# A change to a kernel

A Trainium2 kernel in raw Bass. Each change is traced through the code before it is run; then its result is given, and at the end why.

## The inputs

From the reference program:

~~~python
D_MODEL = 1024
BATCH = 1
SEQ = 512
DEPTH = 2
CHUNK = 64
Q_BLOCK = 128
N_MIXERS = 3
D_FF = 2816
EPS = 1e-6
A_HEADS = 8
A_KV_HEADS = 2
A_GROUP = A_HEADS // A_KV_HEADS
A_HEAD_DIM = 128
IDX_HEADS = 8
IDX_DIM = 64
TOPK_MAX = 256
A_SIZES = (A_HEADS * A_HEAD_DIM, A_KV_HEADS * A_HEAD_DIM, A_KV_HEADS * A_HEAD_DIM, IDX_HEADS * IDX_DIM, IDX_DIM, IDX_HEADS)
B_HEADS = 8
B_HEAD_DIM = 128
B_SIZES = (B_HEADS * B_HEAD_DIM, B_HEADS * B_HEAD_DIM, B_HEADS * B_HEAD_DIM, B_HEADS, B_HEADS * B_HEAD_DIM)
C_HEADS = 4
C_KEY_DIM = D_MODEL // 2
C_VAL_DIM = D_MODEL
C_HK = C_KEY_DIM // C_HEADS
C_HV = C_VAL_DIM // C_HEADS
C_GATE_RANK = 16
C_GATE_TAU = 16.0
C_SIZES = (C_KEY_DIM, C_KEY_DIM, C_VAL_DIM, C_VAL_DIM, C_GATE_RANK)
N_A = len(range(0, DEPTH, N_MIXERS))
N_B = len(range(1, DEPTH, N_MIXERS))
N_C = len(range(2, DEPTH, N_MIXERS))
kernel_name = "hybrid_dsa_fox_gla_macaron_adaln"
_drawn_inputs = setup_inputs
def setup_inputs(seed: int = 0) -> dict:
    key = jax.random.key(seed)
    ks = jax.random.split(key, 24)
    nrm = lambda k, shape, s: jax.random.normal(k, shape, jnp.float32) * s
    D = D_MODEL
    return {
        "x": nrm(ks[0], (BATCH, SEQ, D), 1.0),
        "c": nrm(ks[1], (BATCH, D), 1.0),
        "mod_w": nrm(ks[2], (DEPTH, D, 9 * D), 0.5 * D ** -0.5),
        "mod_b": nrm(ks[3], (DEPTH, 9 * D), 0.02),
        "ffn1_w_gu": nrm(ks[4], (DEPTH, D, 2 * D_FF), D ** -0.5),
        "ffn1_w_down": nrm(ks[5], (DEPTH, D_FF, D), D_FF ** -0.5),
        "ffn2_w_gu": nrm(ks[6], (DEPTH, D, 2 * D_FF), D ** -0.5),
        "ffn2_w_down": nrm(ks[7], (DEPTH, D_FF, D), D_FF ** -0.5),
        "post_gain": 1.0 + nrm(ks[8], (DEPTH, D), 0.02),
        "dsa_w_in": nrm(ks[9], (N_A, D, sum(A_SIZES)), D ** -0.5),
        "dsa_q_gain": 1.0 + nrm(ks[10], (N_A, A_HEAD_DIM), 0.02),
        "dsa_k_gain": 1.0 + nrm(ks[11], (N_A, A_HEAD_DIM), 0.02),
        "dsa_w_out": nrm(ks[12], (N_A, A_HEADS * A_HEAD_DIM, D), (A_HEADS * A_HEAD_DIM) ** -0.5),
        "fox_w_in": nrm(ks[13], (N_B, D, sum(B_SIZES)), D ** -0.5),
        "fox_f_bias": jax.random.uniform(ks[14], (N_B, B_HEADS), jnp.float32, 1.0, 4.0),
        "fox_q_gain": 1.0 + nrm(ks[15], (N_B, B_HEAD_DIM), 0.02),
        "fox_k_gain": 1.0 + nrm(ks[16], (N_B, B_HEAD_DIM), 0.02),
        "fox_w_out": nrm(ks[17], (N_B, B_HEADS * B_HEAD_DIM, D), (B_HEADS * B_HEAD_DIM) ** -0.5),
        "gla_w_in": nrm(ks[18], (N_C, D, sum(C_SIZES)), D ** -0.5),
        "gla_w_gate_up": nrm(ks[19], (N_C, C_GATE_RANK, C_KEY_DIM), C_GATE_RANK ** -0.5),
        "gla_b_gate": nrm(ks[20], (N_C, C_KEY_DIM), 0.1),
        "gla_o_gain": 1.0 + nrm(ks[21], (N_C, C_HV), 0.02),
        "gla_w_out": nrm(ks[22], (N_C, C_VAL_DIM, D), C_VAL_DIM ** -0.5),
    }
def setup_inputs(seed=0):
    import zlib
    import numpy as np
    out = dict(_drawn_inputs(seed))
    spreads = {}
    factors = {'dsa_q_gain': 8.0, 'dsa_k_gain': 8.0, 'fox_q_gain': 21.596, 'fox_k_gain': 8.0}
    for name, (base, spread) in spreads.items():
        noise = np.random.default_rng([zlib.crc32(name.encode()), seed]).standard_normal(out[name].shape)
        drawn = base * np.exp(spread * noise) if base else spread * noise
        out[name] = __import__('jax').numpy.asarray(drawn.astype(out[name].dtype))
    for name, factor in factors.items():
        out[name] = (out[name] * factor).astype(out[name].dtype)
    return out
~~~

## The kernel

This version passes the check below. Parts that the changes do not touch are left out, as marked.

~~~python
from contextlib import ExitStack
import concourse.bass as bass
from concourse import mybir
from concourse.alu_op_type import AluOpType as ALU
F32 = mybir.dt.float32
F32R = mybir.dt.float32r
BF16 = mybir.dt.bfloat16
ACT = mybir.ActivationFunctionType
P = 128
D = 1024
SEQ = 512
KT = D // P
NB = SEQ // P
D_FF = 2816
FF_TILES = D_FF // P
THIRDS = [(0, 8), (8, 8), (16, FF_TILES - 16)]
EPS = 1e-6
HEADS = 8
# ... lines 19 to 24 left out
EARLY = 6
# ... lines 26 to 29 left out
RING = 4
# ... lines 31 to 38 left out
KEYS = 1280
# ... lines 40 to 50 left out
AHEAD_ST = [1, 1, 2, 2, 3, 3, 5, 5, 6, 6]
AHEAD_OF = [range(0, 4), range(4, 6), range(6, 10), range(0)]
FFN_TILES = [MOD_FIRST, MOD_FIRST + 48, MOD_FIRST + 96, 2 * MOD_COLS]
def third_units(f, t):
    base = FFN_BASE[f] + sum(2 * THIRDS[u][1] + KT for u in range(t))
    return base, base + 2 * THIRDS[t][1]
HALF = SEQ // 2
WHOLE = KT // 2
LAST_DOWN = third_units(3, 2)[1]
def up_tiles(f, t, pair):
# ... lines 61 to 63 left out
    first = FFN_TILES[f] + per_third * t + 2 * pair
    return range(first, first + 2)
def down_tiles(f, t, d):
    if f >= 2 or t == 2:
# ... lines 68 to 73 stand in the diff
    return 3 * min(J, HEADS) + NB * max(J - HEADS, 0)
def build(nc, xt, cvec, columns, mod_t, w_units, out):
    ctx = ExitStack()
    with ctx:
        def sb(name, shape, dt=F32):
            return ctx.enter_context(nc.sbuf_tensor(name, shape, dt))
        def sem(name):
            return ctx.enter_context(nc.semaphore(name))
        wraw = sb("wraw", [P, RING, KT, P])
        whi = sb("whi", [P, RING, KT, P], F32R)
        wlo = sb("wlo", [P, RING, KT, P], F32R)
        xT = sb("xT", [P, KT, SEQ])
        h_hi = sb("h_hi", [P, KT, SEQ], F32R)
        h_lo = sb("h_lo", [P, KT, SEQ], F32R)
        hid_hi = sb("hid_hi", [P, KT, SEQ], F32R)
        hid_lo = sb("hid_lo", [P, KT, SEQ], F32R)
        mod_tile = sb("mod_tile", [P, D])
        cond = sb("cond", [P, D])
        act_tmp = sb("act_tmp", [P, 2, SEQ])
        dve_tmp = sb("dve_tmp", [P, 2, SEQ])
        sq = sb("sq", [P, 2, SEQ])
        ssum = sb("ssum", [P, SEQ])
# ... lines 96 to 114 left out
        rowsum = sb("rowsum", [P, 4, NB])
        rowinv = sb("rowinv", [P, 4, NB])
# ... lines 117 to 127 stand in the diff
            return arena[:, at:at + n]
        mod_slot = [piece(D * n, D) for n in range(6)] + [mod_tile[:, :], act_tmp.rearrange("p a n -> p (a n)")]
        ring_slot = [mod_tile[:, :]] + [piece(n * D, D) for n in (2, 3, 4)]
# ... lines 131 to 154 left out
        fox_qk = piece(0, 2 * SEQ).rearrange("p (t n) -> p t n", t=2)
        fox_vT = piece(1024, SEQ)
        fox_sig = piece(1536, 2 * SEQ).rearrange("p (t n) -> p t n", t=2)
        fox_nb = piece(2560, 2 * SEQ).rearrange("p (t n) -> p t n", t=2)
# ... lines 159 to 164 stand in the diff
            return ap.rearrange("q (p b) -> q b p", b=NB)
        low = [ctx.enter_context(nc.psum_tensor(f"bank{i}", [P, SEQ], F32)) for i in range(4)]
        middle = ctx.enter_context(nc.psum_tensor("bank45", [P, 2, SEQ], F32))
        high = [ctx.enter_context(nc.psum_tensor(f"bank{i}", [P, SEQ], F32)) for i in (6, 7)]
        bank = [b[:, :] for b in low] + [middle[:, n, :] for n in range(2)] + [b[:, :] for b in high]
# ... lines 170 to 175 left out
        FOX_S_BANK, FOX_VB, FOX_OUT = (4, 5, 6, 2), 3, (0, 1, 4, 3, 0, 1, 4, 3)
# ... lines 177 to 184 left out
        raw_in = [sem(f"raw_in{s}") for s in range(RING)]
        hi_ready, lo_ready, unit_done, evicted = sem("hi_ready"), sem("lo_ready"), sem("unit_done"), sem("evicted")
# ... lines 187 to 196 left out
        normed, h_rounded, h_ready = sem("normed"), sem("h_rounded"), sem("h_ready")
        act_out, hid_rounded, hid_ready = sem("act_out"), sem("hid_rounded"), sem("hid_ready")
# ... lines 199 to 204 left out
        shift_summed = sem("shift_summed")
        linked = sem("linked")
        iq_rounded, ik_rounded, ik_split = sem("iq_rounded"), sem("ik_rounded"), sem("ik_split")
        iw_ready = sem("iw_ready")
        ik_spread, iw_turned, dots_done, relu_ready, relu_used = (
            sem("ik_spread"), sem("iw_turned"), sem("dots_done"), sem("relu_ready"), sem("relu_used"))
        qk_sq, qk_stat, k_ready = sem("qk_sq"), sem("qk_stat"), sem("k_ready")
        root_out, root_in, cum_out = sem("root_out"), sem("root_in"), sem("cum_out")
        nb_in = [sem("nb_in0"), sem("nb_in1")]
        v_turned, v_rounded, v_ready = sem("v_turned"), sem("v_rounded"), sem("v_ready")
        q_rounded, q_split, qk_normed, qk_rounded = sem("q_rounded"), sem("q_split"), sem("qk_normed"), sem("qk_rounded")
        s_done, masked, negmax_ready, exp_done, p_ready = (
            sem("s_done"), sem("masked"), sem("negmax_ready"), sem("exp_done"), sem("p_ready"))
        p_turned, pt_rounded, pt_ready = sem("p_turned"), sem("pt_rounded"), sem("pt_ready")
        inverted, pv_done, gated = sem("inverted"), sem("pv_done"), sem("gated")
        fox_turned, fox_rounded, fox_split = sem("fox_turned"), sem("fox_rounded"), sem("fox_split")
        fz_ready, ls_ready, cum_ready = sem("fz_ready"), sem("ls_ready"), sem("cum_ready")
# ... lines 222 to 227 stand in the diff
        def ahead_first(a):
# ... lines 229 to 238 left out
        def tokens(h):
            return slice(0, SEQ) if h is None else slice(h * HALF, (h + 1) * HALF)
        def adds(d, h):
            return 7 * (SUMS_BEFORE[7] - 1) + d + (3 if h else 0)
        @block.sync
# ... lines 244 to 250 stand in the diff
                    sp.wait_ge(mod_done, t - MOD_SLOTS + 1)
                sp.dma_start(tile_slot(t), mod_t[first_tile(t), :, :]).then_inc(first_in[t % MOD_SLOTS], 16)
            def load_ahead(a):
                sp.dma_start(ahead[a % 2], w_units[AHEAD_UNITS[a], :, :]).then_inc(ahead_in[a % 2], 16)
            for k in range(KT):
                sp.dma_start(xT[:, k, :], xt[k, :, :]).then_inc(x_in[k], 16)
# ... lines 257 to 266 left out
            for f in range(4):
                for t, (f0, k) in enumerate(THIRDS):
                    up, down = third_units(f, t)
# ... lines 270 to 288 left out
            for h in range(2):
                for d in range(0, KT, 1 + h):
                    sp.wait_ge(posted, KT * (h + 1) + d + 1)
                    sp.dma_start(out[d, :, h * HALF:(h + 1) * HALF], xT[:, d, h * HALF:(h + 1) * HALF]).then_inc(stored, 16)
            sp.wait_ge(stored, 32 * KT)
        @block.gpsimd
        def _(pool):
# ... lines 296 to 303 left out
                               pattern=[[-1, P]], channel_multiplier=1).then_inc(const_ready, 1)
# ... lines 305 to 315 stand in the diff
                pool.tensor_tensor(wlo[:, s, :, :], wraw[:, s, :, :], whi[:, s, :, :].bitcast(F32), ALU.subtract)\
                    .then_inc(lo_ready, 1)
            for k in range(KT):
# ... lines 319 to 322 left out
                pool.tensor_tensor(h_lo[:, k, :], sq[:, k % 2, :], h_hi[:, k, :].bitcast(F32), ALU.subtract)\
# ... lines 324 to 330 stand in the diff
            def lo(n):
                pool.wait_ge(hi_ready, n + 1)
                pool.wait_ge(lo_ready, n)
                pool.tensor_tensor(wlo[:, n % RING, :, :], wraw[:, n % RING, :, :],
# ... lines 335 to 341 stand in the diff
            pool.wait_ge(root_out, 16)
# ... lines 343 to 345 left out
            for j in range(HEADS):
                if j == 3:
                    for g in range(KV_HEADS):
                        pool.wait_ge(qk_rounded, g + 1)
# ... lines 350 to 361 stand in the diff
                pool.wait_ge(inverted, j + 1)
                pool.wait_ge(p_ready, NB)
# ... lines 364 to 385 stand in the diff
                pool.wait_ge(root_out, 16 * (j + 2))
# ... lines 387 to 389 left out
                if j == 0:
                    pool.wait_ge(cum_ready, 1)
                    pool.dma_start(cum_rows[:, :], cum[0:HEADS, :]).then_inc(cum_out, 16)
                    pool.wait_ge(cum_out, 16)
# ... lines 394 to 400 stand in the diff
        ROOTS_BEFORE = list(range(8))
        LAST_UNIT = {st: down + KT + 3 for st, down in (
            (1, third_units(0, 2)[1]), (2, DSA_BASE + 17), (3, third_units(1, 2)[1]), (5, third_units(2, 2)[1]),
            (6, FOX_BASE + 33), (7, third_units(3, 2)[1]))}
        @block.scalar
        def _(act):
            def hi(s, i=0):
                if s >= UNITS:
# ... lines 409 to 416 stand in the diff
                    act.wait_ge(first_added, k - 2)
                act.activation(ssum[:, :] if k == 0 else sq[:, k % 2, :], xT[:, k, :], ACT.Square).then_inc(sq_ready, 1)
            def square(st, d):
                if d == 0:
                    act.wait_ge(stat_done, SUMS_BEFORE[st])
                    act.activation(ssum[:, :], xT[:, 0, :], ACT.Square).then_inc(sq_ready, 1)
                else:
                    if d >= 3:
                        act.wait_ge(ssum_added, 7 * (SUMS_BEFORE[st] - 1) + d - 2)
                    act.activation(sq[:, d % 2, :], xT[:, d, :], ACT.Square).then_inc(sq_ready, 1)
            def round_h(st, s):
                v, sh, _ = modulation(st)
                for k in range(KT):
                    if k == 1:
                        act.wait_ge(normed, KT * v + 2)
                        act.activation(ssum[:, :], bank[RB], ACT.Copy).then_inc(rb_kept, 1)
# ... lines 433 to 443 left out
            def first_h(k):
                act.wait_ge(normed, k + 1)
                if k >= 2:
                    act.wait_ge(h_ready, k - 1)
# ... lines 448 to 450 left out
                act.activation(h_hi[:, k, :], sq[:, k % 2, :], ACT.Copy).then_inc(h_rounded, 1)
            def ffn(f, st):
                for t, (f0, k) in enumerate(THIRDS):
                    up, down = third_units(f, t)
                    gate_first = t == 2
                    def up_body(up, i, h0, early=False):
                        for q in range(2):
                            s = up + 2 * q
                            if early and q == 0:
                                act.wait_ge(evicted, s + 1)
                                act.activation(act_tmp[:, 0, :], sq[:, 0, :], ACT.Silu, bias=shift_at(FFN_ST[f], 0),
                                               scale=1.0).then_inc(act_out, 1)
                                act.wait_ge(early_gated, f)
# ... lines 464 to 470 stand in the diff
                            if gate_first:
# ... lines 472 to 483 stand in the diff
                            up_body(up + 4, i, 2)
                    else:
                        with act.Fori(0, k // 2) as i:
                            up_body(up, i, 0)
# ... lines 488 to 493 left out
            def gain_square(d):
                if d >= 3:
                    act.wait_ge(gsum_added, d - 2)
                dst = gain_sum if d == 0 else gain_sq[:, d % 2, :]
                act.activation(dst, xT[:, d, :], ACT.Square, scale=gains[:, d:d + 1]).then_inc(gsq_ready, 1)
# ... lines 499 to 524 left out
            def down_stats(down, st):
                if st not in NORM:
                    last_stats(down)
                    return
                for d in range(KT):
                    act.wait_ge(evicted, down + d + 1)
                    square(st, d)
                    if st == 3:
                        gain_square(d)
                    v, _, column = modulation(st)
                    if d == 0:
                        act.wait_ge(shift_ready, v)
                    act.activation(h_hi[:, d, :], xT[:, d, :], ACT.Copy, scale=column[:, d:d + 1])\
                        .then_inc(early_rounded, 1)
                    hi(down + d + 4)
# ... lines 540 to 725 left out
        def _(dve):
# ... lines 727 to 729 left out
                ins.then_inc(linked, 1)
                dve.wait_ge(linked, links[0])
# ... lines 732 to 740 stand in the diff
                    dve.wait_ge(first_in[t % MOD_SLOTS], 16 * (t // MOD_SLOTS + 1))
# ... lines 742 to 744 left out
                src = tile_slot(t)
# ... lines 746 to 749 left out
            def add_sq(st, d):
                if 1 <= d:
# ... lines 752 to 754 left out
                    dve.tensor_tensor(ssum[:, :], ssum[:, :], sq[:, d % 2, :], ALU.add).then_inc(ssum_added, 1)
# ... lines 756 to 774 left out
            def last_roots(h):
# ... lines 776 to 778 left out
                dve.tensor_scalar(v, bank[OB][:, at], 1.0 / D, EPS, ALU.mult, ALU.add).then_inc(var_ready, 1)
# ... lines 780 to 786 left out
                dve.tensor_tensor(root[:, 0, 1, at], y, root[:, 0, 0, at].bitcast(F32), ALU.subtract)\
                    .then_inc(root_ready, 1)
# ... lines 789 to 795 stand in the diff
                    at = tokens(h)
# ... lines 797 to 799 left out
                    dve.tensor_tensor(ssum[:, at], ssum[:, at], sq[:, d % 2, at], ALU.add).then_inc(ssum_added, 1)
# ... lines 801 to 841 left out
            def prepare(st):
                v, base, _ = modulation(st)
# ... lines 844 to 849 left out
            def shift_sum(a):
                _, base, _ = modulation(AHEAD_ST[a])
                src = ahead[a % 2].rearrange("p (k n) -> p k n", k=KT)
# ... lines 853 to 857 left out
            def early_lower(st, d):
                v, _, column = modulation(st)
# ... lines 860 to 880 left out
            def norm(st, s, take_early, late=False):
# ... lines 882 to 912 left out
                dve.wait_ge(h_ready, KT * (v + 1))
            def make_gate(layer, which):
                base = MOD_COLS * layer + 3 * KT * which + 2 * KT
# ... lines 916 to 922 stand in the diff
                                         op0=ALU.mult, op1=ALU.add).then_inc(evicted, 1)
            def add_gain(d):
                if d >= 1:
# ... lines 926 to 928 left out
                    dve.tensor_tensor(gain_sum, gain_sum, gain_sq[:, d % 2, :], ALU.add).then_inc(gsum_added, 1)
            def down_stats(down, st, g):
                for d in range(KT):
                    add_x(down + d, d, 0, g, OUT_BANK[st][d] if st in OUT_BANK else None)
                    if d == 0:
                        prepare(st)
                    add_sq(st, d - 1)
                    if st == 3:
                        add_gain(d - 1)
                    if 1 <= d < KT - 1:
                        lo(down + d + 3)
                        early_lower(st, d - 1)
                add_sq(st, KT - 1)
                if st == 3:
                    add_gain(KT - 1)
                early_lower(st, KT - 2)
                early_lower(st, KT - 1)
# ... lines 946 to 948 left out
            def ffn(f, st):
                for t, (f0, k) in enumerate(THIRDS):
                    up, down = third_units(f, t)
                    tile0 = HID_BASE[("ffn", f)] + f0
# ... lines 953 to 958 stand in the diff
                            dve.scalar_tensor_tensor(out=dve_tmp[:, 0, :], in0=sq[:, 1, :], scalar=shift_at(FFN_ST[f], 1),
                                                     in1=act_tmp[:, 0, :], op0=ALU.add, op1=ALU.mult)\
                                .then_inc(early_gated, 1)
# ... lines 962 to 973 stand in the diff
                            for a in AHEAD_OF[f]:
# ... lines 975 to 986 left out
                        make_gate(f // 2, 2 * (f % 2))
# ... lines 988 to 994 stand in the diff
                        last_down(down, gate)
                    else:
                        down_stats(down, st, gate)
# ... lines 998 to 1282 left out
        def _(pe):
# ... lines 1284 to 1287 left out
            def with_lo(dst, s, k, lo_, last):
                return pe.matmul(dst, whi[:, s % RING, k, :], lo_, start=False, stop=last)
            def keep_warm(n):
# ... lines 1291 to 1297 stand in the diff
                    if ready is not None:
                        pe.wait_ge(hid_rounded, ready + k + 1)
                    with_hi(dst, s, k, A_hi[:, k, :], k == 0)
                    if ready is not None:
                        pe.wait_ge(hid_ready, ready + k + 1)
                    ins = with_lo(dst, s, k, A_lo[:, k, :], k == K - 1)
                ins.then_inc(unit_done, 1)
            def begin(s, free):
                pe.wait_ge(lo_ready, s + 1)
                pe.wait_ge(evicted, free)
            def section(s, dst, k0, k1, A_hi, A_lo, hid=None, v=None):
                for k in range(k0, k1):
                    if v is not None:
                        pe.wait_ge(h_ready, KT * v + k + 1)
                    if hid is not None:
                        pe.wait_ge(hid_rounded, hid + k + 1)
                    with_hi(dst, s, k, A_hi[:, k, :], k == 0)
                    if hid is not None:
                        pe.wait_ge(hid_ready, hid + k + 1)
                    ins = with_lo(dst, s, k, A_lo[:, k, :], k == KT - 1)
# ... lines 1318 to 1324 stand in the diff
                    if v is not None:
                        pe.wait_ge(h_rounded, KT * v + k + 1)
                    for q in range(2):
                        with_hi(bank[banks[q]][:, :], s + q, k, h_hi[:, k, :], k == 0)
                    if v is not None:
                        pe.wait_ge(h_ready, KT * v + k + 1)
# ... lines 1331 to 1336 stand in the diff
                        column = root[:, j % 2, part, at + b:at + b + 1].broadcast_to([P, P])
                        ins = pe.matmul(dst[:, b * P:(b + 1) * P], column, ident_r[:, :], start=(part == 0),
# ... lines 1339 to 1354 left out
            def shift_columns(st):
                first = AHEAD_ST.index(st)
                n = 2 if st == 3 else 4
                pe.wait_ge(shift_summed, first + n)
                for u in range(n):
                    pe.matmul(bank[SHIFT_BANK][:, u:u + 1], wsum[:, u, :], ones[:, 0:1], start=(u == 0), stop=True,
                              skip_group_check=True)
# ... lines 1362 to 1389 left out
            def ffn(f, st=None):
                v = NORM[st][0] if f else None
                for t, (f0, k) in enumerate(THIRDS):
                    up, down = third_units(f, t)
                    def up_body(up, i, first):
                        for q in range(2):
                            s = up + 2 * q
                            if first and q == 0:
# ... lines 1398 to 1404 stand in the diff
                            up_body(up, 0, True)
                        with pe.Fori(0, k // 2 - 1) as i:
                            up_body(up + 4, i, False)
                    else:
                        with pe.Fori(0, k // 2) as i:
                            up_body(up, i, False)
                    tile0 = HID_BASE[("ffn", f)] + f0
                    def down_body(i, q0, n):
# ... lines 1413 to 1419 stand in the diff
                        last_down(down, k, tile0)
                    else:
                        down_body(0, 0, KT)
            def last_down(down, K, tile0):
# ... lines 1424 to 1433 left out
                def last_spread(h):
# ... lines 1435 to 1439 left out
                                            start=(part == 0), stop=(part == 1))
# ... lines 1441 to 1447 stand in the diff
                            pe.wait_ge(hid_rounded, tile0 + k + 1)
                        with_hi(bank[s % 4][:, at], s, k, hid_hi[:, k, at], k == 0)
                        if d == 0:
                            pe.wait_ge(hid_ready, tile0 + k + 1)
# ... lines 1452 to 1454 left out
                    ins.then_inc(unit_done, 1)
# ... lines 1456 to 1494 left out
            def first_units():
# ... lines 1496 to 1504 left out
                for k in range(KT):
                    last = part(0, k)
# ... lines 1507 to 1679 left out
            def fox_score(j):
                pe.wait_ge(k_ready, 4 + 2 * j)
                pe.wait_ge(scaled, NB * j)
                for b in range(NB):
                    w = (b + 1) * P
                    dst = bank[FOX_S_BANK[b]]
# ... lines 1686 to 1738 left out
HID_BASE = {("ffn", 0): 0, "dsa": 22, ("ffn", 1): 30, ("ffn", 2): 52, "fox": 74, ("ffn", 3): 82}
# ... lines 1740 to 1792 left out
~~~

## The check

Each version is built for the chip and then run in the instruction-level simulator with its race detector on. The run must end, and the outputs must be finite and agree with the reference within bounds. A version can fail by a data race, a semaphore race, a deadlock, NaN or inf, wrong values, a read of memory that it has not written, or a refusal by the build. The simulator fills memory that was never written with NaN and refuses most reads of bytes that still belong to an earlier tile. The race detector takes semaphore waits and drains, with what follows from them, as order. Queue order serves between TensorE's matmuls and transposes, except in the row-tile case below; on another engine it does not order a compute instruction's write after an earlier compute instruction's read, whatever the distance. It also counts as data races, when nothing orders them, two engines on one PSUM bank and 32-partition quadrant, reads included; two matmuls from different row tiles of one tiling mode into one bank and quadrant; and two Pool instructions in which different Q7 cores both read or both write the same 16 partitions, the cores being counted from each operand's start partition. A wait on an engine's compute instruction covers its earlier compute instructions. Most reads of SBUF or PSUM bytes last written under another tensor's name are refused, padding included.

## Change 1, to the kernel above

~~~diff
--- before.py
+++ after.py
@@ -68,6 +68,33 @@
         return range(0)
     first = FFN_TILES[f] + 24 * t + 16 + d
     return range(first, first + 1)
+SUM_FFN = (3,)
+PLAIN_PAIRS = 4
+SUM_PAIRS = [third_units(f, t)[0] + 2 * n for f in SUM_FFN for t in range(3)
+             for n in range(0 if t else PLAIN_PAIRS, THIRDS[t][1])]
+PRODUCTS = 7
+def job(s):
+    return s + (PRODUCTS - 2) * sum(a < s for a in SUM_PAIRS)
+def summed(s):
+    return s in SUM_PAIRS or s - 1 in SUM_PAIRS
+def part_of(s, p):
+    return (third_start(s) + p // 2) % RING, 4 * (p % 2)
+def third_start(s):
+    return max(third_units(f, t)[0] for f in range(4) for t in range(3) if third_units(f, t)[0] <= s)
+def split_free(s):
+    if not summed(s - RING):
+        return job(s - RING) + 1
+    last = max(a for a in SUM_PAIRS if a < s)
+    return job(last) + min(2 * (s - last - 2) + 2, PRODUCTS)
+def part_free(s, p):
+    if s - 2 in SUM_PAIRS:
+        return job(s - 2) + p + 1
+    return job(s - RING + p // 2) + 1
+def raw_free(s):
+    a = s - RING
+    if not summed(a):
+        return job(a) + 1
+    return job(a) + PRODUCTS - 1 if a in SUM_PAIRS else job(a - 1) + PRODUCTS
 def dot_at(m):
     return m % 3 + 1, 2 * (m // 6) + m % 2
 def turned_before(J):
@@ -117,11 +144,14 @@
         iw = sb("iw", [P, NB * 8])
         top8 = sb("top8", [P, 8])
         deviation = sb("deviation", [P, NB])
-        qk = sb("qk", [P, 4, SEQ], F32R)
-        pt_hi = sb("pt_hi", [P, KEYS], F32R)
-        pt_lo = sb("pt_lo", [P, KEYS], F32R)
-        v_hi = sb("v_hi", [P, 2, NB, P], F32R)
-        v_lo = sb("v_lo", [P, 2, NB, P], F32R)
+        mix = sb("mix", [P, 4 * SEQ + 2 * KEYS + 4 * NB * P], F32R)
+        def mixed(at, n):
+            return mix[:, at:at + n]
+        qk = mixed(0, 4 * SEQ).rearrange("p (t n) -> p t n", t=4)
+        pt_hi, pt_lo = mixed(4 * SEQ, KEYS), mixed(4 * SEQ + KEYS, KEYS)
+        v_hi, v_lo = (mixed(4 * SEQ + 2 * KEYS + n * 2 * NB * P, 2 * NB * P)
+                      .rearrange("p (g b n) -> p g b n", g=2, b=NB) for n in range(2))
+        t_hi, t_lo = ([mixed(D * (3 * n + m), D).rearrange("p (k n) -> p k n", k=4) for m in range(3)] for n in range(2))
         ARENA = 6400
         arena = sb("arena", [P, ARENA])
         def piece(at, n):
@@ -159,6 +189,32 @@
         fox_S = [piece(3584, KEYS), piece(4864, KEYS)]
         cum = piece(4864, SEQ)
         fox_kb, dsa_kb = sq[:, 1, :], pt_lo[:, 0:KV_HEADS * SEQ].bitcast(F32)
+        hsum = piece(0, KT * SEQ).rearrange("p (k n) -> p k n", k=KT)
+        wcomb = piece(KT * SEQ, 4 * SEQ).rearrange("p (w k n) -> p w k n", w=4, k=4)
+        x_keep = (sq[:, 0, 0:HALF], piece(KT * SEQ + 4 * SEQ, HALF))
+        u2, u3, z_keep = sq[:, 0, HALF:SEQ], sq[:, 1, 0:HALF], sq[:, 1, HALF:SEQ]
+        ups = ssum[:, :]
+        first, second = slice(0, HALF), slice(HALF, SEQ)
+        low_k, high_k = slice(0, 4), slice(4, KT)
+        T_SUMS = ((hsum[:, low_k, first], t_hi[0], t_lo[0]), (hsum[:, low_k, second], t_hi[2], t_lo[2]),
+                  (hsum[:, high_k, second], t_hi[1], t_lo[1]),
+                  (hsum[:, high_k, first], h_hi[:, low_k, second], h_lo[:, low_k, second]))
+        MOVING = ((h_hi[:, low_k, first], h_lo[:, low_k, first]), (t_hi[1], t_lo[1]), (t_hi[0], t_lo[0]),
+                  (h_hi[:, high_k, first], h_lo[:, high_k, first]), (t_hi[2], t_lo[2]),
+                  (h_hi[:, high_k, second], h_lo[:, high_k, second]),
+                  (h_hi[:, low_k, second], h_lo[:, low_k, second]))
+        MOVING_SUM = (0, 3, 1, 0, 2, 0, 4)
+        def sum_banks(s):
+            return bank[s % 4][:, first], bank[(s + 1) % 4][:, first], bank[4 + s % 4 // 2][:, first]
+        def weight_part(s, p):
+            if p in (0, 3):
+                return wraw[:, s % RING, 4 * (p // 3):4 * (p // 3) + 4, :]
+            if p == 6:
+                return wraw[:, (s + 1) % RING, high_k, :]
+            return wcomb[:, (0, 1, 0, 0, 2, 3)[p], :, :]
+        def split_part(tile, s, p):
+            ring, k = part_of(s, p)
+            return tile[:, ring, k:k + 4, :]
         def by_block(ap):
             return ap.rearrange("q (b p) -> q b p", b=NB)
         def from_row(ap):
@@ -222,6 +278,9 @@
         scaled = sem("scaled")
         gsq_ready, gsum_added = sem("gsq_ready"), sem("gsum_added")
         stored, deviation_ready = sem("stored"), sem("deviation_ready")
+        h_summed, t_summed, t_rounded, t_split = sem("h_summed"), sem("t_summed"), sem("t_rounded"), sem("t_split")
+        w_combined, x_kept, z_kept = sem("w_combined"), sem("x_kept"), sem("z_kept")
+        u2_ready, u3_ready, c12_ready, ups_ready = sem("u2_ready"), sem("u3_ready"), sem("c12_ready"), sem("ups_ready")
         k_roots = nc.dram_tensor("k_roots", (HEADS + KV_HEADS, SEQ), F32).ap()
         cum_rows = nc.dram_tensor("cum_rows", (HEADS, SEQ), F32).ap()
         block = ctx.enter_context(nc.Block())
@@ -244,7 +303,7 @@
         def _(sp):
             def load(s, k=KT):
                 if s >= RING:
-                    sp.wait_ge(lo_ready, s - RING + 1)
+                    sp.wait_ge(lo_ready, raw_free(s))
                 sp.dma_start(wraw[:, s % RING, 0:k, :], w_units[s, :, 0:k * P].rearrange("p (k n) -> p k n", k=k)).then_inc(raw_in[s % RING], 16)
             def first_mod(t):
                 if t >= MOD_SLOTS:
@@ -305,11 +364,11 @@
             def fetch(t):
                 pool.wait_ge(mod_done, max(t - MOD_RING + 1, MOD_FIRST))
                 pool.dma_start(tile_slot(t), mod_t[t, :, :]).then_inc(ring_in[t % MOD_RING], 16)
-            def job(j, n, at=0):
+            def root_job(j, n, at=0):
                 pool.wait_ge(var_ready, j + 1)
                 pool.tensor_tensor(rstd[:, j % 2, at:at + n], var[:, j % 2, at:at + n], minus_half[:, 0:n], ALU.pow)\
                     .then_inc(rstd_ready, 1)
-            job(0, 4)
+            root_job(0, 4)
             def first_lo(s):
                 pool.wait_ge(hi_ready, s + 1)
                 pool.wait_ge(lo_ready, s)
@@ -324,7 +383,7 @@
                     .then_inc(h_ready, 1)
             for t in range(FFN_TILES[0], FFN_TILES[1]):
                 fetch(t)
-            job(1, 4)
+            root_job(1, 4)
             pool.wait_ge(evicted, DSA_BASE + 1)
             pool.dma_start(ikd[64:128, :], ikx[0:64, :]).then_inc(ik_spread, 16)
             pool.dma_start(act_tmp[0:8, 0, :], ikx[64:72, :]).then_inc(ik_spread, 16)
@@ -335,7 +394,7 @@
                                    whi[:, n % RING, :, :].bitcast(F32), ALU.subtract).then_inc(lo_ready, 1)
             for n in range(8, 12):
                 lo(DSA_BASE + n)
-            job(2, 8)
+            root_job(2, 8)
             pool.wait_ge(rstd_ready, 3)
             pool.dma_start(k_roots[HEADS:HEADS + KV_HEADS, :].rearrange("g (p b) -> p g b", b=NB),
                            rstd[:, 0, 0:KV_HEADS * NB].rearrange("p (g b) -> p g b", g=KV_HEADS)).then_inc(root_out, 16)
@@ -350,12 +409,12 @@
                         pool.tensor_tensor(qk[:, 2 + g, :], dsa_k[:, g, :], qk[:, g, :].bitcast(F32), ALU.subtract)\
                             .then_inc(k_ready, 1)
                 if j == HEADS - 1:
-                    job(4, NB * (HEADS - EARLY), NB * EARLY)
+                    root_job(4, NB * (HEADS - EARLY), NB * EARLY)
                 pool.wait_ge(q_rounded, j + 1)
                 pool.tensor_tensor(hid_lo[:, j, :], act_tmp[:, j % 2, :], hid_hi[:, j, :].bitcast(F32), ALU.subtract)\
                     .then_inc(q_split, 1)
                 if j == EARLY:
-                    job(3, NB * EARLY)
+                    root_job(3, NB * EARLY)
                 lo(DSA_BASE + 12 + j)
             for j in range(1, HEADS):
                 slot = j % len(dsa_S)
@@ -364,22 +423,22 @@
                 for b in range(NB):
                     sb_ = dsa_S[slot][:, BOFF[b]:BOFF[b] + (b + 1) * P]
                     pool.tensor_scalar(sb_, sb_, rowinv[:, slot, b:b + 1], None, ALU.mult).then_inc(p_ready, 1)
-            job(5, 4)
+            root_job(5, 4)
             for t in range(FFN_TILES[1], FFN_TILES[2]):
                 if t == FFN_TILES[1]:
                     pool.wait_ge(p_turned, turned_before(HEADS))
                 fetch(t)
-            job(6, 4)
-            job(7, 4)
+            root_job(6, 4)
+            root_job(7, 4)
             for t in range(FFN_TILES[2], FFN_TILES[3]):
                 fetch(t)
-            job(8, 4)
+            root_job(8, 4)
             def fetch_bias(j):
                 if j > 1:
                     pool.wait_ge(masked, NB * (HEADS + j - 1))
                 pool.dma_start(fox_nb[:, j % 2, :], cum_rows[j:j + 1, :].broadcast_to([P, SEQ])).then_inc(nb_in[j % 2], 16)
             for j in range(HEADS):
-                job(9 + j, 8)
+                root_job(9 + j, 8)
                 pool.wait_ge(rstd_ready, 10 + j)
                 pool.dma_start(k_roots[j, :].rearrange("(p b) -> p b", b=NB), rstd[:, (9 + j) % 2, NB:2 * NB])\
                     .then_inc(root_out, 16)
@@ -394,7 +453,51 @@
                     fetch_bias(0)
                 if j + 1 < HEADS:
                     fetch_bias(j + 1)
-            job(17, 4)
+            root_job(17, 4)
+            def sum_h():
+                for k in range(KT):
+                    pool.wait_ge(h_ready, KT * 5 + k + 1)
+                    pool.tensor_tensor(hsum[:, k, :], h_hi[:, k, :].bitcast(F32), h_lo[:, k, :].bitcast(F32), ALU.add)\
+                        .then_inc(h_summed, 1)
+            def combine_h(n):
+                h11, h12 = hsum[:, low_k, first], hsum[:, low_k, second]
+                h21, h22 = hsum[:, high_k, first], hsum[:, high_k, second]
+                dst, a, b = ((h11, h12, h11), (h12, h22, h12), (h22, h22, h11), (h21, h21, h22))[n]
+                pool.tensor_tensor(dst, a, b, ALU.subtract).then_inc(t_summed, 1)
+            def combine_w(s, w):
+                n = SUM_PAIRS.index(s)
+                if n:
+                    pool.wait_ge(lo_ready, job(SUM_PAIRS[n - 1]) + (3, 2, 5, 6)[w])
+                g, u = s % RING, (s + 1) % RING
+                a11, a12, a21, a22 = wraw[:, g, low_k, :], wraw[:, g, high_k, :], wraw[:, u, low_k, :], wraw[:, u, high_k, :]
+                if w == 0:
+                    pool.wait_ge(raw_in[g], 16 * (s // RING + 1))
+                    pool.wait_ge(raw_in[u], 16 * ((s + 1) // RING + 1))
+                    pool.tensor_tensor(wcomb[:, 0, :, :], a21, a22, ALU.add).then_inc(w_combined, 1)
+                elif w == 1:
+                    pool.wait_ge(w_combined, 4 * n + 1)
+                    pool.tensor_tensor(wcomb[:, 1, :, :], wcomb[:, 0, :, :], a11, ALU.subtract).then_inc(w_combined, 1)
+                elif w == 2:
+                    pool.tensor_tensor(wcomb[:, 2, :, :], a11, a21, ALU.subtract).then_inc(w_combined, 1)
+                else:
+                    pool.wait_ge(w_combined, 4 * n + 2)
+                    pool.tensor_tensor(wcomb[:, 3, :, :], a12, wcomb[:, 1, :, :], ALU.subtract).then_inc(w_combined, 1)
+            sum_h()
+            s0 = SUM_PAIRS[0]
+            pool.wait_ge(h_summed, KT)
+            combine_h(0)
+            combine_w(s0, 0)
+            combine_h(1)
+            pool.wait_ge(t_summed, 2)
+            combine_h(2)
+            combine_w(s0, 1)
+            pool.wait_ge(t_summed, 3)
+            combine_h(3)
+            combine_w(s0, 2)
+            combine_w(s0, 3)
+            for s in SUM_PAIRS[1:]:
+                for w in range(4):
+                    combine_w(s, w)
         NORM_JOB = [0, 1, 5, 6, 7, 8, 17, 18]
         SUMS_BEFORE = [0, 1, 2, 3, 3, 4, 5, 6]
         POST_RB = 4
@@ -409,8 +512,51 @@
                     return
                 act.wait_ge(raw_in[s % RING], 16 * (s // RING + 1) + 16 * i)
                 if s >= RING:
-                    act.wait_ge(unit_done, s - RING + 1 + RING * i)
+                    act.wait_ge(unit_done, split_free(s) + RING * i)
                 act.activation(whi[:, s % RING, :, :], wraw[:, s % RING, :, :], ACT.Copy).then_inc(hi_ready, 1)
+            def part_hi(s, p):
+                n = SUM_PAIRS.index(s)
+                if p in (0, 3):
+                    act.wait_ge(raw_in[s % RING], 16 * (s // RING + 1))
+                elif p == 6:
+                    act.wait_ge(raw_in[(s + 1) % RING], 16 * ((s + 1) // RING + 1))
+                else:
+                    act.wait_ge(w_combined, 4 * n + (0, 2, 1, 0, 3, 4)[p])
+                act.wait_ge(unit_done, part_free(s, p))
+                act.activation(split_part(whi, s, p), weight_part(s, p), ACT.Copy).then_inc(hi_ready, 1)
+            def next_hi(s, p):
+                if s + 2 in SUM_PAIRS:
+                    part_hi(s + 2, p)
+                elif p in (1, 3, 5, 6):
+                    hi(s + 2 + (1, 3, 5, 6).index(p))
+            def round_t(m):
+                if m == 3:
+                    act.wait_ge(unit_done, job(SUM_PAIRS[0]))
+                src, dst, _ = T_SUMS[m]
+                act.wait_ge(t_summed, m + 1)
+                act.activation(dst, src, ACT.Copy).then_inc(t_rounded, 1)
+            def sum_pair(s, tile):
+                n, j, q = SUM_PAIRS.index(s), job(s), tile % 2
+                x, _, z = sum_banks(s)
+                act.wait_ge(unit_done, j + 1)
+                act.wait_ge(evicted, s - 2)
+                act.activation(x_keep[q], x, ACT.Copy).then_inc(x_kept, 1)
+                next_hi(s, 0)
+                next_hi(s, 1)
+                act.wait_ge(unit_done, j + 3)
+                act.wait_ge(evicted, s)
+                act.activation(z_keep, z, ACT.Copy).then_inc(z_kept, 1)
+                next_hi(s, 2)
+                act.wait_ge(unit_done, j + 4)
+                act.activation(act_tmp[:, q, first], x, ACT.Silu)
+                next_hi(s, 3)
+                next_hi(s, 4)
+                act.wait_ge(c12_ready, n + 1)
+                act.activation(act_tmp[:, q, second], act_tmp[:, q, second], ACT.Silu).then_inc(act_out, 1)
+                next_hi(s, 5)
+                next_hi(s, 6)
+                act.wait_ge(evicted, s + 2)
+                act.activation(hid_hi[:, tile, :], dve_tmp[:, q, :], ACT.Copy).then_inc(hid_rounded, 1)
             def first_square(k):
                 act.wait_ge(x_in[k], 16)
                 if k >= 3:
@@ -464,7 +610,7 @@
                                 act.activation(hid_hi[:, bass.ds(h0, 1), :], dve_tmp[:, 0:1, :], ACT.Copy)\
                                     .then_inc(hid_rounded, 1)
                                 continue
-                            act.wait_ge(unit_done, s + 2 + 4 * i)
+                            act.wait_ge(unit_done, job(s) + 2 + 4 * i)
                             if s >= 4:
                                 act.wait_ge(evicted, s - 2 + 4 * i)
                             act.activation(act_tmp[:, q, :], bank[s % 4][:, :], ACT.Silu).then_inc(act_out, 1)
@@ -472,12 +618,33 @@
                                 act.wait_ge(evicted, s + 2 + 4 * i)
                                 act.activation(hid_hi[:, bass.ds(i * 2 + h0 + q, 1), :], dve_tmp[:, q:q + 1, :],
                                                ACT.Copy).then_inc(hid_rounded, 1)
-                            hi(s + 4, i)
-                            hi(s + 5, i)
+                            if s + 4 in SUM_PAIRS:
+                                into = s + 4 if s + 2 not in SUM_PAIRS else s + 2
+                                for p in range(4) if into == s + 4 else range(4, PRODUCTS):
+                                    part_hi(into, p)
+                            else:
+                                hi(s + 4, i)
+                                hi(s + 5, i)
                             if not gate_first:
                                 act.wait_ge(evicted, s + 2 + 4 * i)
                                 act.activation(hid_hi[:, bass.ds(i * 2 + h0 + q, 1), :], dve_tmp[:, q:q + 1, :],
                                                ACT.Copy).then_inc(hid_rounded, 1)
+                    if f in SUM_FFN:
+                        if t == 0:
+                            up_body(up, 0, 0, True)
+                            up_body(up + 4, 0, 2)
+                            for m in range(4):
+                                round_t(m)
+                        for tile in range(0 if t else PLAIN_PAIRS, k):
+                            sum_pair(up + 2 * tile, tile)
+                        if t < 2:
+                            for q in range(4):
+                                hi(down + q + 4)
+                            for p in range(PRODUCTS):
+                                part_hi(down + KT, p)
+                        else:
+                            down_stats(down, st)
+                        continue
                     if t == 0:
                         up_body(up, 0, 0, f > 0)
                         with act.Fori(0, k // 2 - 1) as i:
@@ -732,9 +899,50 @@
             def lo(s, i=0):
                 if s >= UNITS:
                     return
-                dve.wait_ge(hi_ready, s + 1 + RING * i)
+                dve.wait_ge(hi_ready, job(s) + 1 + RING * i)
                 dve.tensor_tensor(wlo[:, s % RING, :, :], wraw[:, s % RING, :, :], whi[:, s % RING, :, :].bitcast(F32),
                                   ALU.subtract).then_inc(lo_ready, 1)
+            def part_lo(s, p):
+                dve.wait_ge(hi_ready, job(s) + p + 1)
+                hi_ = split_part(whi, s, p)
+                dve.tensor_tensor(split_part(wlo, s, p), weight_part(s, p), hi_.bitcast(F32), ALU.subtract)\
+                    .then_inc(lo_ready, 1)
+            def next_lo(s, p):
+                if s + 2 in SUM_PAIRS:
+                    part_lo(s + 2, p)
+                elif p in (1, 3, 5, 6):
+                    lo(s + 2 + (1, 3, 5, 6).index(p))
+            def split_t(m):
+                src, hi_, dst = T_SUMS[m]
+                dve.wait_ge(t_rounded, m + 1)
+                dve.tensor_tensor(dst, src, hi_.bitcast(F32), ALU.subtract).then_inc(t_split, 1)
+            def sum_pair(s, tile, outs, rounded):
+                n, j, q = SUM_PAIRS.index(s), job(s), tile % 2
+                _, y, z = sum_banks(s)
+                next_lo(s, 0)
+                dve.wait_ge(x_kept, n + 1)
+                dve.wait_ge(unit_done, j + 2)
+                dve.tensor_tensor(u2, y, x_keep[q], ALU.add).then_inc(u2_ready, 1)
+                for p in (1, 2, 3):
+                    next_lo(s, p)
+                dve.wait_ge(unit_done, j + 5)
+                dve.tensor_tensor(u3, y, x_keep[q], ALU.add).then_inc(u3_ready, 1)
+                dve.wait_ge(z_kept, n + 1)
+                dve.wait_ge(u3_ready, n + 1)
+                dve.tensor_tensor(ups[:, second], u3, z_keep, ALU.add).then_inc(ups_ready, 1)
+                next_lo(s, 4)
+                dve.wait_ge(unit_done, j + 6)
+                dve.tensor_tensor(act_tmp[:, q, second], z, u2, ALU.add).then_inc(c12_ready, 1)
+                next_lo(s, 5)
+                dve.wait_ge(unit_done, j + 7)
+                dve.tensor_tensor(ups[:, first], y, x_keep[q], ALU.add).then_inc(ups_ready, 1)
+                dve.wait_ge(act_out, outs)
+                dve.wait_ge(ups_ready, 2 * n + 2)
+                dve.tensor_tensor(dve_tmp[:, q, :], act_tmp[:, q, :], ups, ALU.mult).then_inc(evicted, 2)
+                next_lo(s, 6)
+                dve.wait_ge(hid_rounded, rounded)
+                dve.tensor_tensor(hid_lo[:, tile, :], dve_tmp[:, q, :], hid_hi[:, tile, :].bitcast(F32), ALU.subtract)\
+                    .then_inc(hid_ready, 1)
             def mod_column(t):
                 if t < MOD_FIRST:
                     col = first_tile(t)
@@ -789,7 +997,7 @@
             def last_down(down, g):
                 def add_last(n, d, h):
                     at = tokens(h)
-                    dve.wait_ge(unit_done, down + n + 1)
+                    dve.wait_ge(unit_done, job(down) + n + 1)
                     dve.scalar_tensor_tensor(out=xT[:, d, at], in0=bank[(down + d) % 4][:, at], scalar=g[:, d:d + 1],
                                              in1=xT[:, d, at], op0=ALU.mult, op1=ALU.add).then_inc(evicted, 1)
                 def sum_square(n, d, h):
@@ -916,7 +1124,7 @@
                 dve.wait_ge(mod_done, base + KT)
                 link(dve.tensor_scalar(gate[:, :], modc[:, base:base + KT], 0.5, None, ALU.mult))
             def add_x(s, d, i, g, at=None):
-                dve.wait_ge(unit_done, s + 1 + 4 * i)
+                dve.wait_ge(unit_done, job(s) + 1 + 4 * i)
                 at = s % 4 if at is None else at
                 dve.scalar_tensor_tensor(out=xT[:, bass.ds(i * 4 + d, 1), :], in0=bank[at].unsqueeze(1),
                                          scalar=g[:, bass.ds(i * 4 + d, 1)], in1=xT[:, bass.ds(i * 4 + d, 1), :],
@@ -953,6 +1161,9 @@
                     pair0 = PAIR_BASE[f] + f0
                     for n in range(k):
                         s, q = up + 2 * n, n % 2
+                        if s in SUM_PAIRS:
+                            sum_pair(s, n, pair0 + n + 1, tile0 + n + 1)
+                            continue
                         dve.wait_ge(act_out, pair0 + n + 1)
                         if f and t == n == 0:
                             dve.wait_ge(evicted, s + 2)
@@ -962,12 +1173,19 @@
                         else:
                             dve.tensor_tensor(dve_tmp[:, q, :], act_tmp[:, q, :], bank[(s + 1) % 4][:, :], ALU.mult)\
                                 .then_inc(evicted, 2)
-                            if t < 2:
+                            if s + 4 in SUM_PAIRS:
+                                into = s + 4 if s + 2 not in SUM_PAIRS else s + 2
+                                for p in range(4) if into == s + 4 else range(4, PRODUCTS):
+                                    part_lo(into, p)
+                            elif t < 2:
                                 lo(s + 4)
                                 lo(s + 5)
                         dve.wait_ge(hid_rounded, tile0 + n + 1)
                         dve.tensor_tensor(hid_lo[:, n, :], dve_tmp[:, q, :], hid_hi[:, n, :].bitcast(F32),
                                           ALU.subtract).then_inc(hid_ready, 1)
+                        if s + 2 in SUM_PAIRS:
+                            for m in range(4):
+                                split_t(m)
                         if t == 2:
                             lo(s + 4)
                             lo(s + 5)
@@ -988,7 +1206,11 @@
                     if t < 2:
                         for d in range(KT):
                             add_x(down + d, d, 0, gate)
-                            lo(down + d + 4)
+                            if d < 4 or f not in SUM_FFN:
+                                lo(down + d + 4)
+                            else:
+                                for p in range(2 * d - 8, min(2 * d - 6, PRODUCTS)):
+                                    part_lo(down + KT, p)
                             for m in down_tiles(f, t, d):
                                 mod_column(m)
                     elif f == 3:
@@ -1291,7 +1513,7 @@
                 for _ in range(n):
                     pe.matmul(bank[MODB][:, :], ident_r[:, :], hid_hi[:, 0, :], start=True, stop=True)
             def unit(s, i, dst, K, A_hi, A_lo, free, ready=None):
-                pe.wait_ge(lo_ready, s + 1 + RING * i)
+                pe.wait_ge(lo_ready, job(s) + 1 + RING * i)
                 if free > 0 or not isinstance(i, int):
                     pe.wait_ge(evicted, free + RING * i)
                 for k in range(K):
@@ -1318,7 +1540,7 @@
                 if k1 == KT:
                     ins.then_inc(unit_done, 1)
             def pair(s, i, banks, free, v=None):
-                pe.wait_ge(lo_ready, s + 2 + RING * i)
+                pe.wait_ge(lo_ready, job(s) + 2 + RING * i)
                 if s > 2 or not isinstance(i, int):
                     pe.wait_ge(evicted, free + RING * i)
                 for k in range(KT):
@@ -1331,6 +1553,29 @@
                     for q in range(2):
                         ins = with_lo(bank[banks[q]][:, :], s + q, k, h_lo[:, k, :], k == KT - 1)
                 ins.then_inc(unit_done, 2)
+            def sum_pair(s):
+                n, j = SUM_PAIRS.index(s), job(s)
+                x, y, z = sum_banks(s)
+                pe.wait_ge(evicted, s - 2)
+                for p, dst in enumerate((x, y, z, x, y, z, y)):
+                    if p == 3:
+                        pe.wait_ge(x_kept, n + 1)
+                    if p == 4:
+                        pe.wait_ge(u2_ready, n + 1)
+                    if p == 5:
+                        pe.wait_ge(z_kept, n + 1)
+                    if p == 6:
+                        pe.wait_ge(u3_ready, n + 1)
+                    if n == 0 and MOVING_SUM[p]:
+                        pe.wait_ge(t_split, MOVING_SUM[p])
+                    pe.wait_ge(lo_ready, j + p + 1)
+                    w_hi, w_lo = split_part(whi, s, p), split_part(wlo, s, p)
+                    for k in range(4):
+                        m_hi, m_lo = (m[:, k, :] for m in MOVING[p])
+                        pe.matmul(dst, w_hi[:, k, :], m_hi, start=p < 3 and k == 0, stop=False, skip_group_check=True)
+                        pe.matmul(dst, w_lo[:, k, :], m_hi, start=False, stop=False, skip_group_check=True)
+                        ins = pe.matmul(dst, w_hi[:, k, :], m_lo, start=False, stop=k == 3, skip_group_check=True)
+                    ins.then_inc(unit_done, 1)
             def spread(dst, j, at):
                 for b in range(NB):
                     for part in range(2):
@@ -1398,7 +1643,13 @@
                                 early(s, st)
                             else:
                                 pair(s, i, (s % 4, (s + 1) % 4), s - 2, v if first else None)
-                    if t == 0:
+                    if f in SUM_FFN:
+                        if t == 0:
+                            up_body(up, 0, True)
+                            up_body(up + 4, 0, False)
+                        for tile in range(0 if t else PLAIN_PAIRS, k):
+                            sum_pair(up + 2 * tile)
+                    elif t == 0:
                         if f == 0:
                             first_units()
                         else:
@@ -1413,7 +1664,9 @@
                         for q in range(q0, n):
                             s = down + q
                             unit(s, i, bank[s % 4][:, :], k, hid_hi, hid_lo, s - 3, tile0 if q == 0 else None)
-                    if t < 2:
+                    if t < 2 and f in SUM_FFN:
+                        down_body(0, 0, KT)
+                    elif t < 2:
                         with pe.Fori(0, 2) as i:
                             down_body(i, 0, 4)
                     elif f == 3:
@@ -1441,7 +1694,7 @@
                     ins.then_inc(rb_ready, 1)
                 for n, d, h in last_units():
                     s, at = down + d, tokens(h)
-                    pe.wait_ge(lo_ready, s + 1)
+                    pe.wait_ge(lo_ready, job(s) + 1)
                     pe.wait_ge(evicted, s + 1 if h else s - 3)
                     for k in range(K):
                         if d == 0:
~~~

### Trace

1. Hunks in the diff's order.
- Module level: `SUM_PAIRS`, `job`, `part_of`, `split_free`, `part_free`, `raw_free`. Each summed pair counts 7 jobs instead of 2.
- `qk`, `pt_*`, `v_*` become views of `mix`; new views `t_hi`, `t_lo`.
- New views `hsum`, `wcomb`, `x_keep`, `u2`, `u3`, `z_keep`, `ups` in `arena`, `sq`, `ssum`; `sum_banks` on banks 0 to 5.
- Eleven new semaphores.
- SP `load` waits `lo_ready >= raw_free(s)`.
- Pool: `job` renamed `root_job`; new `sum_h`, `combine_h`, `combine_w`.
- ACT: `hi`, `part_hi`, `round_t`, `sum_pair`, unrolled `ffn` for f=3.
- DVE: `lo`, `part_lo`, `split_t`, `sum_pair`, `job()` in waits.
- PE: `job()` in waits, `sum_pair`, unrolled loops.

2. Space. `mix` has 2048 + 2560 + 2048 = 6656 elements, the sum of the five tensors it replaces. The six `t` views end at 6144. In `arena`, `hsum` is 0:4096, `wcomb` 4096:6144 (4×4×128) and `x_keep[1]` 6144:6400, which ends at `ARENA = 6400`. No SBUF or PSUM is added. Pool operands are all SBUF, and each DVE add has one PSUM input at most.

3. Counts. With U the first up unit of f=3, `SUM_PAIRS` is U+8 to U+14, U+24 to U+38, U+48 to U+58: 18 pairs. `job(U+8)` = U+8, `job(U+10)` = U+15, `job(U+16)` = U+36. A third spans 24 units, so ring slots keep their phase. For `hi(U+16..U+19)`, `split_free` gives `job(U+14)` + 2, 4, 6, 7: the products that last read slots 0 to 3 of that third. These agree with `part_of`.

4. Arithmetic. The intended values are T1 = h12−h11, T3 = h22−h12, T2 = h22−T1, and h21−T2. `wcomb` holds S1 = a21+a22, S2 = S1−a11, S3 = a11−a21, S4 = a12−S2. x = a11·h11, then + a12·h21 (gate, first half). u2 = S2·T2 + a11·h11. z = S1·T1, then + S4·h22, and z + u2 is the gate's second half. u3 = u2 + S3·T3, and u3 + `z_keep` is up, second half. y + a22·(h21−T2) + `x_keep` is up, first half. `MOVING_SUM` (0,3,1,0,2,0,4) matches the order of `T_SUMS`, and `(0, 2, 1, 0, 3, 4)[p]` matches the order of `w_combined`. The formula is sound.

5. `sum_h`. For k = 0 it waits `h_ready >= 41`, for k = 7 `>= 48`. `pool.wait_ge(h_summed, KT)` precedes `combine_h(0)`, so every byte of `hsum` is written under `arena` before its first read. The last earlier users of those arena bytes are in lines left out.

6. `combine_h` on Pool, in issue order:
- `combine_h(0)`: `(h11, h12, h11)` writes h11 and reads h12 = `hsum[:, low_k, second]`; `t_summed` becomes 1.
- `combine_w(s0, 0)`: n = 0, so no `lo_ready` wait; it waits `raw_in[g]` and `raw_in[u]` only.
- `combine_h(1)`: `(h12, h22, h12)` writes h12.
- `pool.wait_ge(t_summed, 2)` stands after it.

Question: what orders the write of h12 after the read of h12 in `combine_h(0)`? No wait on `t_summed` or `w_combined` lies between them. The `raw_in` waits follow `load(U+8)` and `load(U+9)`, which wait `raw_free` = U+5 and U+6, that is `lo(U+4)` and `lo(U+5)`. DVE issues these in pair U, before any `split_t`, and ACT's matching `hi` come before any `round_t`. Nothing behind those loads waits on `t_summed`. The check does not take queue order on Pool as ordering a write after an earlier read, at any distance. The Trainium skill, "GPSIMD Engine Reference", also states that completion of a Pool instruction gates only what waits on its semaphore. The two accesses to `hsum[:, 0:4, 256:512]` are unordered, on every schedule.

7. The rest of the sequence. `combine_h(2)` reads h11 and writes h22, which `combine_h(1)` read; `wait_ge(t_summed, 2)` closes both. `combine_h(3)` reads the new h22 behind `wait_ge(t_summed, 3)`. `round_t(m)` waits `t_summed >= m+1`. `round_t(3)` overwrites `h_hi[:, low_k, second]` after `unit_done >= U+8`, when all plain units are finished, and `t_summed >= 4` covers the reads in `sum_h`.

8. `wcomb` reuse, n ≥ 1, with j the previous pair's job. w0 waits `lo_ready >= j+3` (part 2, its last reader), w1 j+2, w2 j+5, w3 j+6. Does the previous w3 still read `wcomb[1]` when w1 writes it? `pool.wait_ge(w_combined, 4 * n + 1)` waits on a later Pool instruction and covers it. The previous w1's read of `wcomb[0]` precedes `part_hi` p=1 and hence `lo_ready` j+2.

9. `wraw` reuse. `raw_free(U+12)` = `job(U+8)`+6, the lo of part 5, which follows `w_combined` 4 and so all Pool reads. `raw_free(U+13)` = `job(U+8)`+7, the lo of part 6, the last reader of slot u. Both hold.

10. PSUM, pair s, j = `job(s)`.
- x: PE p0, ACT copy at `unit_done >= j+1`, PE p3 behind `x_kept`, Silu at j+4.
- y: PE p1, `u2` at j+2, p4 behind `u2_ready`, `u3` at j+5, p6 behind `u3_ready`, last read at j+7.
- z: PE p2, ACT copy at j+3, p5 behind `z_kept`, DVE read at j+6 after its own `z_kept` wait.

Pair s+2 uses the other banks. Pair s+4 starts behind `evicted >= s+2`, raised by the multiply that waits `act_out` and follows the DVE reads. Each bank gets one `start=True`, and ACT and DVE reads leave the written-bits alone, so p3 to p6 accumulate. The earlier users of banks 4 and 5 are in lines left out.

11. Scratch. `z_keep` is rewritten behind `evicted >= s`, `x_keep[q]` behind `evicted >= s-2`. On DVE, `u2`, `u3` and `ups` of the next pair come after `dve.wait_ge(hid_rounded, rounded)`, which follows ACT's `evicted >= s+2`. The read of `u2` in the `c12_ready` add is covered by the `u3_ready` wait.

12. Progress. ACT's parts 0 to 3 of U+8 need `w_combined` 2, which needs only the loads and Pool's own `t_summed`. PE's `t_split >= 3` comes from DVE after pair U+6, fed by `round_t` after `up_body(up + 4, 0, 2)`. In the middle pair U+30, `next_hi(s, 1)` needs Pool past `lo_ready` j+3 and j+2, which DVE raised during pair U+28. For the last pair U+58, `next_hi` issues four plain `hi`. No cycle appears in the printed lines.

13. Weighing. Space, operands, arithmetic, PSUM order and progress close in the printed lines. One fault stands: `combine_h(1)` writes h12 with no wait after `combine_h(0)` reads it. It does not depend on timing and comes at the start of the new Pool code, before any summed product. The forecast is a data race on `arena`.

Verdict before the run: it fails with a data race (chance of passing: 10 in 100).

### Result

The version passed the check. It also gave the right result on a Trainium2 chip.

## Why change 1 passed

A near version failed with a data race:

~~~text
PsumBankConflict: PSUM bank conflict (core 0): PE WRITE(bank2) and the earlier Activation READ(bank2) both use PSUM bank 2, partitions 0-31, and nothing orders them: the earlier instruction is Activation instruction #872 and engine PE is only synchronized with Activation instructions through #870.
Prior Instruction I-3717 : ACT Activation wait:S[evicted]>=276 out=[dt.float32@sq_set:[[1024, 128], [1, 256]]] in=[dt.float32@bank2_set:[[512, 128], [1, 256]], 0, 1, 0] func=ActivationFunctionType.Copy  update:S[x_kept]++1
[cut]
~~~

From that version to this one (the hunks that bear on the fault; 2 others are left out):

~~~diff
--- before.py
+++ after.py
@@ -205,4 +205,6 @@
                   (h_hi[:, low_k, second], h_lo[:, low_k, second]))
         MOVING_SUM = (0, 3, 1, 0, 2, 0, 4)
+        def sum_banks(s):
+            return bank[s % 4][:, first], bank[(s + 1) % 4][:, first], bank[4 + s % 4 // 2][:, first]
         def weight_part(s, p):
             if p in (0, 3):
@@ -536,16 +538,16 @@
             def sum_pair(s, tile):
                 n, j, q = SUM_PAIRS.index(s), job(s), tile % 2
-                xy, z = bank[s % 4], bank[(s + 1) % 4]
+                x, _, z = sum_banks(s)
                 act.wait_ge(unit_done, j + 1)
                 act.wait_ge(evicted, s - 2)
-                act.activation(x_keep[q], xy[:, first], ACT.Copy).then_inc(x_kept, 1)
+                act.activation(x_keep[q], x, ACT.Copy).then_inc(x_kept, 1)
                 next_hi(s, 0)
                 next_hi(s, 1)
                 act.wait_ge(unit_done, j + 3)
                 act.wait_ge(evicted, s)
-                act.activation(z_keep, z[:, first], ACT.Copy).then_inc(z_kept, 1)
+                act.activation(z_keep, z, ACT.Copy).then_inc(z_kept, 1)
                 next_hi(s, 2)
                 act.wait_ge(unit_done, j + 4)
-                act.activation(act_tmp[:, q, first], xy[:, first], ACT.Silu)
+                act.activation(act_tmp[:, q, first], x, ACT.Silu)
                 next_hi(s, 3)
                 next_hi(s, 4)
@@ -1554,5 +1556,5 @@
             def sum_pair(s):
                 n, j = SUM_PAIRS.index(s), job(s)
-                x, y, z = bank[s % 4][:, first], bank[s % 4][:, second], bank[(s + 1) % 4][:, first]
+                x, y, z = sum_banks(s)
                 pe.wait_ge(evicted, s - 2)
                 for p, dst in enumerate((x, y, z, x, y, z, y)):
@@ -1571,5 +1573,5 @@
                     for k in range(4):
                         m_hi, m_lo = (m[:, k, :] for m in MOVING[p])
-                        pe.matmul(dst, w_hi[:, k, :], m_hi, start=p in (0, 2) and k == 0, stop=False, skip_group_check=True)
+                        pe.matmul(dst, w_hi[:, k, :], m_hi, start=p < 3 and k == 0, stop=False, skip_group_check=True)
                         pe.matmul(dst, w_lo[:, k, :], m_hi, start=False, stop=False, skip_group_check=True)
                         ins = pe.matmul(dst, w_hi[:, k, :], m_lo, start=False, stop=k == 3, skip_group_check=True)
~~~

The exposed place is PSUM in `sum_pair`. ACT copies `x` at `unit_done >= j + 1`, while PE goes on to p=1 with no wait on that copy; `x_kept` is awaited only at `p == 3`. `sum_banks` makes this safe by giving `x`, `y` and `z` three banks, each opened by `start=p < 3 and k == 0`.

In the near version `x` and `y` were halves of `bank[s % 4]`. The message's read, I-3717, is the `x_keep` copy (`x_kept`++1); its `evicted>=276` is `s - 2`, so `s % 4` is 2. The message is cut before the PE instruction, but p=1 into `[:, second]` is the only product that writes that bank between p=0 and the `x_kept` wait at `p == 3`. The rule is the message's: two engines, one bank and quadrant, no order. The Trainium skill, "PSUM — Partial Sum Buffer", says disjoint columns collide on the chip too.

The Pool write of `h12` after its read has no semaphore order, stands in this version, and was not reported. By the check's wording on queue order the pair is unordered. Why it was not reported is not shown here; both instructions span all partitions from 0, so one Q7 core reads and then writes the same partitions. The Trainium skill, "GPSIMD Engine Reference", has a core begin the next instruction after finishing its share, and places the hazard between different cores. A version with a wait there: not run.

The trace in hindsight. Step 13 rested the forecast on step 6's "The two accesses to `hsum[:, 0:4, 256:512]` are unordered, on every schedule". The missing wait is real. Step 6 cited only half of the GPSIMD warning, which concerns partitions handled by a different core. It never asked which core touches the bytes. The views `hsum[:, low_k, second]` in `combine_h` take every partition from 0, so the same core serves both accesses; the check's wording on queue order makes no exception for that.

Step 6 also says of `lo(U+4)` and `lo(U+5)` that "DVE issues these in pair U". They stand in the `else` of `if f and t == n == 0`, which pair U does not take; their place is not printed. Step 3's "A third spans 24 units" holds for the first two thirds; the last has 6 tiles and spans 20, also a multiple of `RING`. Step 12 says that `w_combined` 2 "needs only the loads and Pool's own `t_summed`"; it also stands behind the `h_ready` waits of `sum_h` and `pool.wait_ge(h_summed, KT)`. Step 10 closed the PSUM order correctly but did not note that p=1 is safe only through separate banks.

To carry over. When a Pool instruction overwrites what an earlier Pool instruction read with no wait or drain between, the check's wording counts the pair as unordered even if the same Q7 core serves both. When PE keeps writing while ACT or DVE reads a partial result, check that each unwaited matmul targets another bank, not merely other columns.
